# A change to a kernel

A Trainium2 kernel in raw Bass. Each change is traced through the code before it is run; then its result is given, and at the end why.

## The inputs

From the reference program:

~~~python
D_MODEL = 1024
BATCH = 1
SEQ = 256
DEPTH = 2
GROUP_WIDTH = D_MODEL // 4
N_GROUPS = 5
MIX_WIDTH = N_GROUPS * GROUP_WIDTH
POOL_WINDOWS = (2, 4, 8, 16)
POOL_CH = GROUP_WIDTH // len(POOL_WINDOWS)
CONV_WIDTH = 31
SHORT_CONV_WIDTH = 3
DIFF_HEADS = 4
DIFF_HEAD_DIM = GROUP_WIDTH // (2 * DIFF_HEADS)
MEM_HEADS = 4
MEM_HEAD_DIM = GROUP_WIDTH // MEM_HEADS
N_MEM = 256
Q_BLOCK = 128
PEER_HEADS = 8
PEER_N_KEYS = 128
PEER_N_EXPERTS = PEER_N_KEYS * PEER_N_KEYS
PEER_TOPK = 16
PEER_QUERY_DIM = 256
PEER_HALF = PEER_QUERY_DIM // 2
PEER_CHUNK = 128
EPS = 1e-6
IN_COLS = 10 * GROUP_WIDTH
IN_SPLITS = (GROUP_WIDTH, 3 * GROUP_WIDTH, 6 * GROUP_WIDTH, 9 * GROUP_WIDTH)
CHUNK = 64
N_MIXERS = 2
CONV_WIDTH_2 = 4
D_RNN = D_MODEL
LRU_BLOCKS = 8
LRU_BLOCK_W = D_RNN // LRU_BLOCKS
RG_C = 8.0
GDN_HEAD_DIM = 128
GDN_HEADS = max(4, D_MODEL // GDN_HEAD_DIM)
GDN_DK = GDN_HEAD_DIM
GDN_DV = GDN_HEAD_DIM
GDN_HK = GDN_HEADS * GDN_DK
GDN_HV = GDN_HEADS * GDN_DV
def setup_inputs(seed=0):
    out = dict(first_inputs(seed))
    for name, value in second_inputs(seed + 1).items():
        if name != "x":
            out[name + "_2"] = value
    return out
def setup_inputs(seed=0):
    import zlib
    import numpy as np
    out = dict(_drawn_inputs(seed))
    spreads = {}
    factors = {'conv_ln_g': 4.605,
     'conv_ln_b': 5.542,
     'diff_qk_norm': 3.674,
     'diff_subln': 5.76,
     'mem_norm': 3.932,
     'mem_qk_norm': 4.085,
     'norm_ffn': 7.346,
     'ada_b_2': 2.859,
     'norm_g_2': 7.913,
     'final_g_2': 8.646,
     'lru_conv_b_2': 8.0,
     'lru_gate_b_2': 24.492,
     'gdn_onorm_g_2': 32.459}
    for name, (base, spread) in spreads.items():
        noise = np.random.default_rng([zlib.crc32(name.encode()), seed]).standard_normal(out[name].shape)
        drawn = base * np.exp(spread * noise) if base else spread * noise
        out[name] = jnp.asarray(drawn.astype(out[name].dtype))
    for name, factor in factors.items():
        out[name] = (out[name] * factor).astype(out[name].dtype)
    return out
~~~

## The kernel

This version passes the check below. Parts that the changes do not touch are left out, as marked.

~~~python
import numpy as np
import concourse.bass as bass
from concourse import mybir
from contextlib import ExitStack
F32 = mybir.dt.float32
U32 = mybir.dt.uint32
F32R = mybir.dt.float32r
BF16 = mybir.dt.bfloat16
ALU = mybir.AluOpType
ACT = mybir.ActivationFunctionType
AX_X = mybir.AxisListType.X
P = 128
D = 1024
KD = D // P
T = 256
# ... lines 16 to 20 left out
NIN = 20
NPROJ = 24
KMIX = NGROUPS * GT
TAPS = 31
SHORT = 3
DH = 32
MH = 64
# ... lines 28 to 36 left out
WSIZE = KMIX * P
# ... lines 38 to 50 left out
C_PSCALE = C_QG + 4
# ... lines 52 to 54 left out
C_POOLW = C_LAM + 4 * DH
# ... lines 56 to 63 left out
NXC = X_DIST + NT * T
ORDER = [2, 3, 4, 5, 0, 1, 12, 13, 14, 15, 16, 17, 6, 7, 8, 9, 10, 11, 18, 19]
N_A, N_GATE, N_POOL, N_SH, N_SB, N_SC, N_Q, N_K, N_V, N_MQ, N_MK, N_MV = 0, 2, 4, 6, 8, 10, 12, 14, 16, 18, 20, 22
# ... lines 67 to 70 left out
N_OUT = NPROJ
N_WQ = N_OUT + KD
# ... lines 73 to 90 left out
DECODE_AT = {at + 4: h for at, h in CHOICE_AT.items()}
EXP_AT = {at + 2: h for at, h in DECODE_AT.items()}
GATES_AT = {at + 8: h for at, h in DECODE_AT.items()}
# ... lines 94 to 112 left out
    def range(self):
        low, high = min(self.nums), max(self.nums)
        assert high - low + 1 == len(self.nums)
        return range(low, high + 1)
class Region:
    def __init__(self, tensor, size):
        self.tensor, self.size, self.at = tensor, size, 0
    def __call__(self, *shape):
        n = int(np.prod(shape))
        view = self.tensor[:, self.at:self.at + n]
        self.at += n
        assert self.at <= self.size, (self.at, self.size)
# ... lines 125 to 131 left out
def first_block(nc, ctx, mem_, ins):
    nc_ps = mem_["ps"]
    xT, xr, big, wring, split, const, work = (mem_[k] for k in ("xT", "xr", "big", "wring", "split", "const", "work"))
# ... lines 135 to 149 left out
    xc = b(NXC)
# ... lines 151 to 167 left out
    inv = xc[:, X_INV:X_INV + GT * T].rearrange("p (a t) -> p a t", a=GT)
    dist = xc[:, X_DIST:X_DIST + NT * T].rearrange("p (a t) -> p a t", a=NT)
    small = b(256)
# ... lines 171 to 177 left out
    r.at = C_GROUP
# ... lines 179 to 200 left out
    r.at = KD * KD * P
# ... lines 202 to 205 left out
    rows_e = [r(ROW) for _ in range((XN_AT - r.at) // ROW)] + mem_["rows"]
# ... lines 207 to 211 left out
    sums_e = [ps_all[:, at:at + D] for at in (6 * 512, 4 * 512)]
    turns_e = [ps_all[:, at:at + D] for at in (0, 2 * 512)]
# ... lines 214 to 253 left out
        nc.vector.scalar_tensor_tensor(w_, w_, 1.0, cact, ALU.mult, ALU.mult, accum_out=cond[:, l, n:n + 1]).then_inc(s("ada_used"), 1)
    def transposes(pe, u):
# ... lines 256 to 260 left out
        for j in range(2 if u < 8 else 4):
            src = mix[:, u % 2, j * P:(j + 1) * P] if u < 8 else probs[:, u % 4, j // 2, (j % 2) * P:(j % 2 + 1) * P]
            last = nc.tensor.transpose(nc_ps[u % 2][:, j * P:(j + 1) * P], src, ident)
# ... lines 264 to 274 left out
    for l in range(LAYERS):
        with nc.Block() as block:
            @block.sync
            def _(sp):
                def load_ada(n):
                    if n >= ADA_SLOTS:
                        sp.wait_ge(s("ada_used"), n - ADA_SLOTS + 1)
                    sp.dma_start(ada[n % ADA_SLOTS], d_ada[l, n]).then_inc(s(f"ada_loaded{n % ADA_SLOTS}"), 16)
                sp.dma_start(par, d_par[l]).then_inc(s("par_loaded"), 16)
                for n in range(N_RING):
                    if n - WSLOTS in PARTED:
                        part_low_wait(sp, PARTED.index(n - WSLOTS))
                    elif n >= WSLOTS:
                        sp.wait_ge(s("w_used"), n - WSLOTS + 1)
                    src = w_source(l, n)
                    sp.dma_start(wring[:, n % WSLOTS, 0:src.shape[1]], src).then_inc(s(f"w_loaded{n % WSLOTS}"), 16)
                    if n == WSLOTS:
                        for m in WQ_AHEAD:
                            sp.dma_start(query_weights(m), d_wq[l, m]).then_inc(s("ahead_loaded"), 16)
                    if n == 0:
                        sp.dma_start(memT, d_mem).then_inc(s("mem_loaded"), 16)
                        sp.dma_start(xc, d_xc).then_inc(s("par_loaded"), 16)
                    if n == 8:
                        sp.wait_ge(s("memn_ready"), KD)
                        sp.dma_start(cact, d_c).then_inc(s("c_loaded"), 16)
# ... lines 300 to 302 left out
                    if n == N_OUT + WSLOTS - 1:
                        for j in range(ADA_SLOTS):
                            if j == 3:
                                sp.wait_ge(s("scores_ready"), 12)
                            if j == 5:
                                sp.wait_ge(s("turned"), 12)
                            load_ada(j)
                        sp.wait_ge(s("sum_diff"), 1)
                        sp.dma_start(sub[:, 0:PH], d_sub[l, 0].rearrange("p (m c) -> p m c", m=PH)).then_inc(s("sub_loaded"), 16)
                        sp.dma_start(sub[:, PH:], d_sub[l, 1].rearrange("p (m c) -> p m c", m=PH)).then_inc(s("sub_loaded"), 16)
            @block.tensor
            def _(pe):
# ... lines 315 to 317 left out
                def sums(out, src, tiles, columns=ones[:, 0:1]):
                    for tt in range(NT):
                        for i in range(tiles):
                            last = nc.tensor.matmul(out[:, tt], src[:, i, tt * P:(tt + 1) * P], columns,
# ... lines 322 to 327 left out
                def total(out, src, ready, first=0, tiles=KD, opened=True, closed=True):
                    for i in range(first, first + tiles):
                        if ready is not None:
                            pe.wait_ge(s(ready), i + 1)
                        last = nc.tensor.matmul(out, ones, src[:, i], start=(opened and i == first), stop=(closed and i == first + tiles - 1))
# ... lines 333 to 335 left out
                for n in range(NPROJ):
                    if n == NIN:
                        pe.wait_ge(s("memn_ready"), KD)
                    if n == N_CONV_MEAN:
# ... lines 340 to 342 left out
                        spread(nc_ps[6][:, T:2 * T], small[:, 4:6].rearrange("p (t c) -> p t c", t=NT)).then_inc(s("spread_mean"), 1)
# ... lines 344 to 349 left out
                    if n == N_CONV_VAR:
# ... lines 351 to 360 left out
                        spread(nc_ps[7][:, T:2 * T], small[:, 6:8].rearrange("p (t c) -> p t c", t=NT)).then_inc(s("spread_var"), 1)
                    src = xn if n < NIN else memn
                    if n not in PARTED:
                        wt = w_tile(n)[:, 0:D].rearrange("p (k c) -> p k c", k=KD)
# ... lines 365 to 375 left out
                    elif n in POSITION_MAJOR:
                        for tt in range(NT):
                            for k in range(KD):
                                last = nc.tensor.matmul(out[:, tt * P:(tt + 1) * P], src[:, k, tt * P:(tt + 1) * P], wt[:, k],
                                                        start=(k == 0), stop=(k == KD - 1))
                    else:
                        for k in range(KD):
                            if n == 0:
                                pe.wait_ge(s("xn_ready"), k + 1)
                            last = nc.tensor.matmul(out[:, 0:T], wt[:, k], src[:, k], start=(k == 0), stop=(k == KD - 1))
# ... lines 386 to 398 left out
                for u in range(12):
# ... lines 400 to 407 left out
                    for j in range(2):
                        if u < 8:
                            h, qt = u // 2, u % 2
                            rows = slice(DH * h, DH * (h + 1))
                            last = nc.tensor.matmul(out[:, j * T:(j + 1) * T], qk[rows, j, qt * P:(qt + 1) * P], qk[rows, 2 + j],
                                                    start=False, stop=True, skip_group_check=True)
                        else:
                            h = u - 8
                            rows = slice(MH * (h % 2), MH * (h % 2 + 1))
                            last = nc.tensor.matmul(out[:, j * T:(j + 1) * T], qk[rows, 4 + h // 2, j * P:(j + 1) * P],
                                                    qk[rows, 6 + h // 2], start=True, stop=True)
# ... lines 419 to 430 left out
                for a in range(2):
                    for h in range(HEADS):
                        rows = slice(MH * (h % 2), MH * (h % 2 + 1))
                        vt = proj[:, (N_V if a == 0 else N_MV) + h // 2]
                        for kt in range(NT):
                            last = nc.tensor.matmul(nc_ps[2 + a][rows, (h // 2) * T:(h // 2 + 1) * T],
# ... lines 437 to 463 left out
                for m in range(KD):
                    wt = w_tile(N_OUT + m)[:, 0:WSIZE].rearrange("p (k c) -> p k c", k=KMIX)
                    if m >= 4:
                        pe.wait_ge(s("out_added"), m - 3)
                    for i, k in enumerate(order):
                        if m == 0 and i % GT == 0:
                            pe.wait_ge(s("cat_ready"), i // (2 * GT) + 1)
                        last = nc.tensor.matmul(nc_ps[4 + m % 4][:, 0:T], wt[:, k], cat[:, k], start=(i == 0), stop=(i == KMIX - 1))
# ... lines 472 to 483 left out
                def query_tile(m):
# ... lines 485 to 488 left out
                    wt = query_weights(m).rearrange("p (k c) -> p k c", k=KD)
                    if m >= 4:
                        pe.wait_ge(s("query_kept"), m - 3)
                    for k in range(KD):
                        last = nc.tensor.matmul(query_bank(m), wt[:, k], xn[:, k], start=(k == 0), stop=(k == KD - 1))
# ... lines 494 to 497 left out
                def first_query(m, tt):
                    wt = w_tile(N_WQ + m)[:, 0:D].rearrange("p (k c) -> p k c", k=KD)
                    for k in range(KD):
                        if m == 0 and tt == 0:
                            pe.wait_ge(s("ffn_ready"), k + 1)
                        last = nc.tensor.matmul(first_query_bank(m, tt), wt[:, k], xn[:, k, tt * P:(tt + 1) * P],
# ... lines 504 to 559 left out
            def _(act):
                def root(src, dst, n, width, ready, done):
                    act.wait_ge(s(ready), 1)
                    nc.scalar.activation(dst, src, ACT.Sqrt, scale=1.0 / width, bias=eps).then_inc(s(done), 1)
                def squares(src, done, ready=None):
                    for k in range(KD):
                        if ready is not None:
                            act.wait_ge(s(ready), k + 1)
                        nc.scalar.activation(sq[:, k], src[:, k], ACT.Square).then_inc(s(done), 1)
# ... lines 569 to 581 left out
                for n in range(NPROJ):
                    if n == N_CONV_MEAN:
                        act.wait_ge(s("sum_conv"), 1)
                        nc.scalar.mul(small[:, 4:6], nc_ps[6][:, 0:2], 1.0 / GW).then_inc(s("mean_conv"), 1)
                    if n == N_CONV_VAR:
                        act.wait_ge(s("pool_out"), 1)
                        for i in range(GT):
                            last = nc.scalar.activation(cat[:, i], nc_ps[5][:, i * T:(i + 1) * T], ACT.Copy,
                                                        scale=par[:, C_PSCALE + i:C_PSCALE + i + 1])
                        last.then_inc(s("pool_kept"), 1)
                        root(nc_ps[7][:, 0:2], small[:, 6:8], 2, GW, "sum_var", "root_conv")
                        act.wait_ge(s("sum_qk"), 1)
                        qs = nc_ps[4][:, 0:NT * 24].rearrange("p (t c) -> p t c", t=NT)
                        rq = small[:, 16:16 + NT * 24].rearrange("p (t c) -> p t c", t=NT)
                        nc.scalar.activation(rq[:, :, 0:8], qs[:, :, 0:8], ACT.Sqrt, scale=1.0, bias=eps_dh)
                        nc.scalar.activation(rq[:, :, 8:16], qs[:, :, 8:16], ACT.Sqrt, scale=1.0 / DH, bias=eps)
                        nc.scalar.activation(rq[:, :, 16:20], qs[:, :, 16:20], ACT.Sqrt, scale=1.0, bias=eps_mh)
                        nc.scalar.activation(rq[:, :, 20:24], qs[:, :, 20:24], ACT.Sqrt, scale=1.0 / MH, bias=eps).then_inc(s("root_qk"), 1)
# ... lines 600 to 618 left out
                for i, g in enumerate((0, 3)):
                    last = nc.scalar.activation(rms_g[g], nc_ps[1][:, i * T:(i + 1) * T], ACT.Sqrt, scale=1.0 / GW, bias=eps)
                last.then_inc(s("root_early"), 1)
                act.wait_ge(s("conv_normed"), 1)
                for i in range(GT):
                    last = nc.scalar.activation(conv[:, 1, i], conv[:, 0, i], ACT.Silu, scale=par[:, C_LNG + i:C_LNG + i + 1],
# ... lines 625 to 627 left out
                nc.scalar.activation(small[:, 100:102], small[:, 102:104], ACT.Exp).then_inc(s("lam_exp"), 1)
                for u in range(12):
# ... lines 630 to 632 left out
                    for j in range(2):
                        c = 112 + 2 * (u % 4) + j
                        last = nc.scalar.activation(probs[:, u % 4, j], nc_ps[4 + u % 4][:, j * T:(j + 1) * T], ACT.Exp, bias=small[:, c:c + 1],
                                                    accum_out=small[:, 128 + 2 * u + j:129 + 2 * u + j])
# ... lines 637 to 653 left out
                nc.scalar.activation(small[:, 8:16], nc_ps[6][:, 0:8], ACT.Sqrt, scale=1.0 / MH, bias=eps).then_inc(s("root_sub"), 1)
                act.wait_ge(s("sum_late"), 1)
                for i, g in enumerate((1, 4)):
                    last = nc.scalar.activation(rms_g[g], nc_ps[1][:, i * T:(i + 1) * T], ACT.Sqrt, scale=1.0 / GW, bias=eps)
# ... lines 658 to 663 left out
                for tt in range(NT):
                    last = nc.scalar.activation(rstd_e[:, tt:tt + 1], nc_ps[2 + tt][:, 511:512], ACT.Sqrt, scale=1.0 / D, bias=eps)
# ... lines 666 to 678 left out
                def score_part(h, tt):
                    return nc.scalar.activation(score[:, h % 4, 2 * tt:2 * tt + 2],
                                                score_bank(h, tt).rearrange("p (a c) -> p a c", a=2),
                                                ACT.Copy, scale=rstd_e[:, tt:tt + 1])
# ... lines 683 to 689 left out
                def best_exp(h):
                    act.wait_ge(s("best_shifted"), h + 1)
                    nc.scalar.activation(ex[:, h], ex[:, h], ACT.Exp).then_inc(s("best_exp"), 1)
                def x_keep(tt):
                    act.wait_ge(s("x_turned"), tt + 1)
                    for c in range(2):
                        last = nc.scalar.activation(x_rows[:, tt, c * 512:(c + 1) * 512], sums_e[tt][:, c * 512:(c + 1) * 512],
                                                    ACT.Copy, scale=rstd_e[:, tt:tt + 1])
                    last.then_inc(s("x_kept"), 1)
                def weight(v):
# ... lines 700 to 706 left out
                    nc.scalar.activation(w, w, ACT.Copy, scale=gate[:, h, tt, a:a + 1]).then_inc(s("gated"), 1)
# ... lines 708 to 710 left out
                    nc.scalar.activation(diag[:, v % NDIAG], ident, ACT.Copy, scale=w).then_inc(s("diag_ready"), 1)
# ... lines 712 to 780 left out
            def _(dve):
# ... lines 782 to 785 left out
                def normed(dst, src, gain, rms_, ready, done):
                    dve.wait_ge(s(ready), 1)
                    for k in range(KD):
                        nc.vector.scalar_tensor_tensor(dst[:, k], src[:, k], gain[:, k:k + 1], rms_, ALU.mult, ALU.mult).then_inc(s(done), 1)
# ... lines 790 to 807 left out
                for j in range(2):
                    a = C_LAM + 2 * DH * j
                    link(nc.vector.tensor_tensor(small[:, 192:192 + DH], par[:, a:a + DH], par[:, a + DH:a + 2 * DH], ALU.mult))
                    link(nc.vector.reduce_sum(small[:, 102 + j:103 + j], small[:, 192:192 + DH], AX_X))
                dve.sem_inc(s("lam_sums"), 1)
# ... lines 813 to 815 left out
                for k in range(TAPS):
                    for i in range(GT):
# ... lines 818 to 823 left out
                        src = hpad[:, i, k:k + T]
                        if k == 0:
                            nc.vector.tensor_scalar(conv[:, 0, i], src, tap, None, ALU.mult).then_inc(s("conv_tap"), 1)
                        else:
                            dve.wait_ge(s("conv_tap"), GT * (k - 1) + i + 1)
                            nc.vector.scalar_tensor_tensor(conv[:, 0, i], src, tap, conv[:, 0, i], ALU.mult, ALU.add).then_inc(s("conv_tap"), 1)
                dve.wait_ge(s("conv_tap"), GT * TAPS)
                dve.sem_inc(s("conv_done"), 1)
                dve.wait_ge(s("short_in"), 1)
                for k in range(SHORT):
                    for i in range(GT):
                        tap = par[:, C_SCONV + i * SHORT + k:C_SCONV + i * SHORT + k + 1]
                        src = spad[:, i, k:k + T]
                        if k == 0:
                            last = nc.vector.tensor_scalar(cat[:, 3 * GT + i], src, tap, None, ALU.mult)
                        else:
                            last = nc.vector.scalar_tensor_tensor(cat[:, 3 * GT + i], src, tap, cat[:, 3 * GT + i], ALU.mult, ALU.add)
# ... lines 841 to 847 left out
                recip(small[:, 6:8], "root_conv", "rstd_conv")
# ... lines 849 to 853 left out
                link(nc.vector.reciprocal(small[:, 16:16 + NT * 24], small[:, 16:16 + NT * 24]))
                rq = small[:, 16:16 + NT * 24].rearrange("p (t c) -> p t c", t=NT)
# ... lines 856 to 862 left out
                for i in range(KD):
                    src = proj[:, N_Q + i] if i < 4 else proj[:, N_MQ + i - 4]
                    gain = par[:, C_QG + i // 2:C_QG + i // 2 + 1]
                    last = nc.vector.scalar_tensor_tensor(qk[:, i], src, gain, nc_ps[4 + i // 2][:, (i % 2) * T:(i % 2 + 1) * T],
# ... lines 867 to 869 left out
                link(nc.vector.tensor_tensor(small[:, 104:105], small[:, 101:102], small[:, 100:101], ALU.subtract))
                link(nc.vector.tensor_tensor(small[:, 104:105], small[:, 104:105], par[:, C_LINIT:C_LINIT + 1], ALU.subtract))
                def maxima(u):
# ... lines 873 to 875 left out
                    nc.vector.tensor_reduce(small[:, 112 + 2 * (u % 4):114 + 2 * (u % 4)], nc_ps[4 + u % 4][:, :].rearrange("p (j k) -> p j k", j=2),
                                            AX_X, ALU.max, negate=True).then_inc(s("max_ready"), 1)
                def combine(u):
                    dve.wait_ge(s("exp_ready"), u + 1)
                    z = small[:, 128 + 2 * u:130 + 2 * u]
                    link(nc.vector.reciprocal(z, z))
                    if u < 8:
                        if u >= 2:
                            dve.wait_ge(s("turned"), u - 1)
                        link(nc.vector.tensor_tensor(z[:, 1:2], z[:, 1:2], small[:, 104:105], ALU.mult))
# ... lines 886 to 903 left out
                link(nc.vector.reciprocal(small[:, 8:16], small[:, 8:16]))
                for tt in range(NT):
                    last = nc.vector.tensor_copy(rexp[:, tt, 0:2].rearrange("p k (h c) -> p (k h) c", h=2),
                                                 small[:, 8 + 4 * tt:12 + 4 * tt].unsqueeze(2).broadcast_to([P, 4, MH]))
                last.then_inc(s("rstd_sub"), 1)
                link(nc.vector.tensor_tensor(small[:, 105:106], par[:, C_SUBLN:C_SUBLN + 1], par[:, C_LINIT + 1:C_LINIT + 2], ALU.mult))
                dve.wait_ge(s("spread_sub"), 1)
                for i in range(GT):
                    last = nc.vector.scalar_tensor_tensor(cat[:, 2 * GT + i], cat[:, 2 * GT + i], small[:, 105:106],
# ... lines 913 to 932 left out
                def choose(a, b):
# ... lines 934 to 955 left out
                    if a is not None and at_a[-1] == NT - 1:
                        dve.sem_inc(s("score_used"), 1)
# ... lines 958 to 990 left out
                def gates(h):
                    dve.wait_ge(s("best_exp"), h + 1)
                    link(nc.vector.reduce_sum(gsum[:, h], ex[:, h], AX_X))
                    link(nc.vector.reciprocal(gsum[:, h], gsum[:, h]))
                    nc.vector.tensor_tensor(gate[:, h], ex[:, h], gsum[:, h].unsqueeze(2).broadcast_to([P, NT, TOPK]), ALU.mult).then_inc(s("gates_ready"), 1)
# ... lines 996 to 1004 left out
                def out_add(tt):
                    dve.wait_ge(s("peer_turned"), tt + 1)
                    at = xT[:, :, tt * P:(tt + 1) * P]
                    link(nc.vector.tensor_tensor(at, at, turns_e[tt].rearrange("p (a t) -> p a t", a=KD), ALU.add))
                choose((0, (0,)), None)
                choose(None, (0, (0,)))
                decode(0, (0,))
                choose((0, (1,)), None)
                choose((1, (0, 1)), (0, (1,)))
                decode(0, (1,))
                gates(0)
                for v in range(UNITS):
                    dot(v)
                    if v in CHOICE_AT:
                        h = CHOICE_AT[v]
                        choose((h + 1, (0, 1)) if h + 1 < PH else None, (h, (0, 1)))
                    if v in DECODE_AT:
                        decode(DECODE_AT[v], (0, 1))
                    if v in GATES_AT:
                        gates(GATES_AT[v])
                    if v == ADD_FIRST_AT:
                        out_add(0)
                out_add(1)
        nc.all_engine_barrier(sems_to_clear=s.range())
LH = 8
CTAPS = 4
RG_C = 8.0
R2 = 5
NPAIR = LH * NT
GRP = 4
LEVELS = (1, 2, 4, 8, 16, 32, 64)
KBANKS = ((4, 5, 6), (7, 0, 1))
Q_NORM = 0
Q_FINAL = Q_NORM + 2 * KD
Q_ADAB = Q_FINAL + KD
Q_LCW = Q_ADAB + 2 * 3 * KD
Q_LCB = Q_LCW + LH * CTAPS
Q_LGB = Q_LCB + LH
Q_LAM = Q_LGB + 2 * LH
Q_GCW = Q_LAM + LH
Q_ONORM = Q_GCW + 3 * LH * CTAPS
Q_ALOG = Q_ONORM + 1
Q_DT = Q_ALOG + LH
NPAR2 = Q_DT + LH
M_TRI, M_LEVEL = 0, P
NMASK = P + len(LEVELS) * P
def softplus_in(nc, dve, link, s, z, w):
    link(nc.vector.tensor_scalar(w[0], z, -1.0, None, ALU.mult))
    link(nc.vector.tensor_tensor(w[0], w[0], z, ALU.min))
    dve.sem_inc(s("sp_in"), 1)
def softplus_out(nc, dve, link, s, out, z, w):
    dve.wait_ge(s("sp_exp"), 1)
    link(nc.vector.tensor_scalar(w[1], w[0], 2.0, None, ALU.add))
    link(nc.vector.reciprocal(w[1], w[1]))
    link(nc.vector.tensor_tensor(w[1], w[1], w[0], ALU.mult))
    link(nc.vector.tensor_tensor(w[2], w[1], w[1], ALU.mult))
    link(nc.vector.tensor_scalar(w[3], w[2], 1.0 / 19, 1.0 / 17, ALU.mult, ALU.add))
    for n in (15, 13, 11, 9, 7, 5, 3, 1):
        link(nc.vector.tensor_tensor(w[3], w[3], w[2], ALU.mult))
        link(nc.vector.tensor_scalar(w[3], w[3], 1.0 / n, None, ALU.add))
    link(nc.vector.tensor_tensor(w[3], w[3], w[1], ALU.mult))
    link(nc.vector.tensor_scalar(w[1], z, 0.0, None, ALU.max))
    link(nc.vector.scalar_tensor_tensor(out, w[3], 2.0, w[1], ALU.mult, ALU.add))
def lru_layer(nc, ctx, m, d_in, d_gate, d_out, d_par):
    ps, xT, big, const, par, cond, ring, split, xr = (m[k] for k in ("ps", "xT", "big", "const", "par2", "cond", "ring2", "split", "xr"))
    s = Sems(nc, ctx, "r_")
    ones, ident, eps = const[:, K_ONES:K_ONES + P], const[:, K_IDENT:K_IDENT + P], const[:, K_EPS:K_EPS + 1]
    b = Region(big, NK * T)
    sq = b(KD, T)
    xn = b(KD, T)
    xpad = b(LH, T + CTAPS - 1)
    xc = b(LH, T)
    zs = b(LH, T)
    rt = b(LH, T)
    it = b(LH, T)
    at = b(LH, T)
    th = b(LH, T)
    hs = b(LH, T)
    rms = b(T)
    small = b(128)
    sp = small[:, 8:16]
# ... lines 1086 to 1093 stand in the diff
        @block.sync
# ... lines 1095 to 1105 stand in the diff
            def tile_of(n):
                pe.wait_ge(s(f"loaded{n % R2}"), 16 * (n // R2 + 1))
                return ring[n % R2].rearrange("p (k c) -> p k c", k=KD)
            def gates(n):
# ... lines 1110 to 1119 stand in the diff
                    pe.wait_ge(s("kept"), n - 3)
                if n < FIRST:
                    wt = tile_of(n)
                    for k in range(KD):
                        pe.wait_ge(s("xn_ready"), k + 1)
                        last = nc.tensor.matmul(ps[n % 4][:, 0:T], wt[:, k], xn[:, k], start=(k == 0), stop=(k == KD - 1))
# ... lines 1126 to 1137 stand in the diff
                    pe.wait_ge(s("x_added"), mm - 3)
                for k in range(KD):
                    if mm == 0 and k % (LH // 2) == 0:
                        pe.wait_ge(s("y_ready"), k // (LH // 2) + 1)
                    last = nc.tensor.matmul(ps[mm % 4][:, 0:T], wt[:, k], hs[:, k], start=(k == 0), stop=(k == KD - 1))
                last.then_inc(s("used"), 1)
        @block.scalar
        def _(act):
            norm_act(nc, act, s, ps[4][:, 0:T], sq, xT, rms, eps)
            modulate_act(nc, act, s, xn, cd)
            for n in range(FIRST, FIRST + SPLITS):
                chunk_high(nc, act, s, split, ring, n, FIRST)
            act.wait_ge(s("sp_in"), 1)
            nc.scalar.activation(w4[0], w4[0], ACT.Exp).then_inc(s("sp_exp"), 1)
            act.wait_ge(s("pads"), 1)
            def gates_keep(n):
                for g in range(2):
                    i = 2 * n + g
                    act.wait_ge(s("gates"), i + 1)
# ... lines 1157 to 1162 stand in the diff
                    tap = Q_LCW + n * CTAPS + CTAPS - 1
                    nc.scalar.activation(xc[:, n], ps[n % 4][:, 0:T], ACT.Identity, scale=par[:, tap:tap + 1],
                                         bias=par[:, Q_LCB + n:Q_LCB + n + 1]).then_inc(s("kept"), 1)
                else:
# ... lines 1167 to 1186 stand in the diff
            nc.gpsimd.memset(xpad[:, :, 0:CTAPS - 1], 0.0).then_inc(s("pads"), 1)
            for i in range(2):
                v = slice(i * (LH // 2), (i + 1) * (LH // 2))
                pool.wait_ge(s("gates_kept"), (i + 1) * LH)
                nc.gpsimd.tensor_tensor(it[:, v], it[:, v], xc[:, v], ALU.mult).then_inc(s("ix_ready"), 1)
        @block.vector
        def _(dve):
            link = Link(dve, s("dve_link"))
            dve.wait_ge(s("par_loaded"), 16)
            link(nc.vector.tensor_tensor(cond[:, :, :], cond[:, :, :], par[:, Q_ADAB:Q_ADAB + 6 * KD].rearrange("p (l c) -> p l c", l=2), ALU.add))
            dve.sem_inc(s("cond_ready"), 1)
            norm_dve(nc, dve, link, s, rms, xT, xn, gain, par[:, Q_NORM:Q_NORM + KD], cd)
            x_parts(nc, dve, s, xr, xn)
            link(nc.vector.tensor_scalar(small[:, 24:32], par[:, Q_LAM:Q_LAM + LH], -1.0, None, ALU.mult))
            softplus_in(nc, dve, link, s, small[:, 24:32], w4)
            for n in range(FIRST, NIN2):
# ... lines 1203 to 1212 stand in the diff
                dve.wait_ge(s("a_ready"), n + 2)
                v = slice(n, n + 2)
                link(nc.vector.tensor_tensor(hs[:, v], at[:, v], at[:, v], ALU.mult))
                nc.vector.scalar_tensor_tensor(flat(th[:, v]), flat(hs[:, v]), 1.0, flat(th[:, v]), ALU.add, ALU.mult).then_inc(s("m2_ready"), 1)
            for i, v in enumerate(halves):
                dve.wait_ge(s("mult_ready"), i + 1)
                dve.wait_ge(s("ix_ready"), i + 1)
                link(nc.vector.tensor_tensor(th[:, v], th[:, v], it[:, v], ALU.mult))
                for n in range(i * HL, (i + 1) * HL):
                    last = nc.vector.tensor_tensor_scan(hs[:, n], at[:, n], th[:, n], 0.0, ALU.mult, ALU.add)
                link(last)
                dve.wait_ge(s("z_ready"), i + 1)
                nc.vector.tensor_tensor(hs[:, v], hs[:, v], zs[:, v], ALU.mult).then_inc(s("y_ready"), 1)
            for mm in range(KD):
                dve.wait_ge(s("used"), N_O + mm + 1)
                nc.vector.scalar_tensor_tensor(xT[:, mm], ps[mm % 4][:, 0:T], cd[:, 2 * KD + mm:2 * KD + mm + 1], xT[:, mm],
                                               ALU.mult, ALU.add).then_inc(s("x_added"), 1)
    nc.all_engine_barrier(sems_to_clear=s.range())
def flat(v):
    return v.rearrange("p a b -> p (a b)")
def causal_conv(nc, dve, s, n0, src, dst, par, at):
    dve.wait_ge(s("kept"), n0 + 2)
    taps = CTAPS - 1
    for j in range(taps):
        for n in (n0, n0 + 1):
            tap = par[:, at + n * CTAPS + j:at + n * CTAPS + j + 1]
            if j > 0:
                dve.wait_ge(s("convolved_tap"), n0 * taps + 2 * j + (n - n0) - 1)
            nc.vector.scalar_tensor_tensor(dst[:, n], src[:, n, j:j + T], tap, dst[:, n], ALU.mult, ALU.add).then_inc(s("convolved_tap"), 1)
    for i in range(2):
        dve.wait_ge(s("convolved_tap"), (n0 + 2) * taps - 1 + i)
        dve.sem_inc(s("convolved"), 1)
def chunk_high(nc, act, s, split, ring, n, first=0):
    act.wait_ge(s(f"loaded{n % R2}"), 16 * (n // R2 + 1))
    if n - first >= SPLITS:
        act.wait_ge(s("used"), n - SPLITS + 1)
    nc.scalar.copy(split[:, n % SPLITS, 0], ring[n % R2]).then_inc(s("hi_done"), 1)
def chunk_low(nc, dve, s, split, ring, n, first=0):
    dve.wait_ge(s("hi_done"), n - first + 1)
    nc.vector.tensor_tensor(split[:, n % SPLITS, 1], ring[n % R2], split[:, n % SPLITS, 0].bitcast(F32), ALU.subtract).then_inc(s("lo_done"), 1)
def chunk_product(nc, pe, s, out, split, xr, n, first=0):
    pe.wait_ge(s("lo_done"), n - first + 1)
    for k in range(KD):
        if n == first:
            pe.wait_ge(s("x_parts"), k + 1)
        for a, x in ((0, 0), (0, 1), (1, 0)):
            last = nc.tensor.matmul(out, split[:, n % SPLITS, a, k * P:(k + 1) * P], xr[:, x, k],
                                    start=(k == 0 and a == 0 and x == 0), stop=(k == KD - 1 and a == 1))
    return last
def x_parts(nc, dve, s, xr, xn):
    for k in range(KD):
        dve.wait_ge(s("xn_ready"), k + 1)
        nc.vector.tensor_copy(xr[:, 0, k], xn[:, k]).then_inc(s("x_high"), 1)
    for k in range(KD):
        dve.wait_ge(s("x_high"), k + 1)
        nc.vector.tensor_tensor(xr[:, 1, k], xn[:, k], xr[:, 0, k].bitcast(F32), ALU.subtract).then_inc(s("x_parts"), 1)
def norm_pe(nc, pe, s, out, sq, ones):
    for k in range(KD):
        pe.wait_ge(s("sq_x"), k + 1)
        last = nc.tensor.matmul(out, ones, sq[:, k], start=(k == 0), stop=(k == KD - 1))
    last.then_inc(s("sum_x"), 1)
def norm_act(nc, act, s, total, sq, xT, rms, eps):
    for k in range(KD):
        nc.scalar.activation(sq[:, k], xT[:, k], ACT.Square).then_inc(s("sq_x"), 1)
    act.wait_ge(s("sum_x"), 1)
    nc.scalar.activation(rms, total, ACT.Sqrt, scale=1.0 / D, bias=eps).then_inc(s("root_x"), 1)
def modulate_act(nc, act, s, xn, cd):
    act.wait_ge(s("cond_ready"), 1)
    for k in range(KD):
        act.wait_ge(s("scaled"), k + 1)
        nc.scalar.activation(xn[:, k], xn[:, k], ACT.Identity, bias=cd[:, k:k + 1]).then_inc(s("xn_ready"), 1)
def norm_dve(nc, dve, link, s, rms, xT, dst, gain, g, cd):
    link(nc.vector.scalar_tensor_tensor(gain, cd[:, KD:2 * KD], 1.0, g, ALU.add, ALU.mult))
    dve.wait_ge(s("root_x"), 1)
    link(nc.vector.reciprocal(rms, rms))
    for k in range(KD):
        nc.vector.scalar_tensor_tensor(dst[:, k], xT[:, k], gain[:, k:k + 1], rms, ALU.mult, ALU.mult).then_inc(s("scaled"), 1)
def gdn_layer(nc, ctx, m, d_in, d_ab, d_out, d_mask, out):
    ps, xT, big, const, par, cond, ring, split, xr = (m[k] for k in ("ps", "xT", "big", "const", "par2", "cond", "ring2", "split", "xr"))
    s = Sems(nc, ctx, "g_")
# ... lines 1293 to 1296 left out
    at_pad = b.at
    pad = b(3 * LH, T + CTAPS - 1)
    end_pad = b.at
# ... lines 1300 to 1302 left out
    b2.at = at_pad
# ... lines 1304 to 1318 left out
    small = m["small2"]
# ... lines 1320 to 1323 left out
    def cols(i):
        return small[:, 16 * i:16 * (i + 1)].rearrange("p (t h) -> p t h", t=NT)
    ab, bb, gg, gc, rk, rq, rb, gl, kb_s, kd_s = (cols(i) for i in range(1, 11))
    w4 = [small[:, 176 + 16 * j:192 + 16 * j].rearrange("p (t h) -> p t h", t=NT) for j in range(4)]
    gain = small[:, 240:248]
# ... lines 1329 to 1333 left out
    NQ = 4 * LH
# ... lines 1335 to 1338 left out
    with nc.Block() as block:
        @block.sync
        def _(sy):
            sy.dma_start(wab, d_ab.rearrange("p (k c) -> p k c", k=KD)).then_inc(s("ab_loaded"), 16)
            for n in range(N_END):
                if n >= R2:
                    sy.wait_ge(s("lo_done" if n - R2 < NQ else "used"), n - R2 + 1)
                src = d_in[n] if n < NQ else d_out[n - NQ]
                sy.dma_start(ring[n % R2], src).then_inc(s(f"loaded{n % R2}"), 16)
                if n == R2 - 1:
                    sy.dma_start(mask, d_mask).then_inc(s("mask_loaded"), 16)
            for k in range(KD):
                sy.wait_ge(s("scaled"), KD + k + 1)
                sy.dma_start(out[:, k], xn[:, k]).then_inc(s("stored"), 16)
            sy.wait_ge(s("stored"), 16 * KD)
        @block.tensor
        def _(pe):
            def tile_of(n):
                pe.wait_ge(s(f"loaded{n % R2}"), 16 * (n // R2 + 1))
                return ring[n % R2].rearrange("p (k c) -> p k c", k=KD)
# ... lines 1359 to 1369 left out
            for n in range(NQ):
                if n >= 4:
                    pe.wait_ge(s("kept"), n - 3)
                chunk_product(nc, pe, s, ps[n % 4][:, 0:T], split, xr, n).then_inc(s("used"), 1)
# ... lines 1374 to 1386 left out
            pe.wait_ge(s("kept"), NQ)
# ... lines 1388 to 1393 left out
            for q in range(NG):
                kk, rows, kq = (ps[i] for i in KBANKS[q % 2])
# ... lines 1396 to 1400 left out
                for j in range(GRP):
# ... lines 1402 to 1404 left out
                    last = nc.tensor.matmul(rows[:, j * P:(j + 1) * P], rb[:, tt, h:h + 1].broadcast_to([P, P]), ident, start=True, stop=True)
# ... lines 1406 to 1498 left out
            for mm in range(KD):
                wt = tile_of(NQ + mm)
                if mm >= 4:
                    pe.wait_ge(s("x_added"), mm - 3)
                for k in range(KD):
                    last = nc.tensor.matmul(ps[4 + mm % 4][:, 0:T], wt[:, k], oT[:, k], start=(k == 0), stop=(k == KD - 1))
                last.then_inc(s("used"), 1)
# ... lines 1506 to 1509 left out
        def _(act):
# ... lines 1511 to 1515 left out
            nc.scalar.activation(w4[0], w4[0], ACT.Exp).then_inc(s("sp_exp"), 1)
            nc.scalar.activation(small[:, 248:256], par[:, Q_ALOG:Q_ALOG + LH], ACT.Exp).then_inc(s("alog_exp"), 1)
# ... lines 1518 to 1521 left out
            for n in range(NQ):
                act.wait_ge(s("used"), n + 1)
                if n < 3 * LH:
                    nc.scalar.copy(pad[:, n, CTAPS - 1:], ps[n % 4][:, 0:T])
                    tap = Q_GCW + n * CTAPS + CTAPS - 1
                    nc.scalar.activation(qkv[:, n], ps[n % 4][:, 0:T], ACT.Copy, scale=par[:, tap:tap + 1]).then_inc(s("kept"), 1)
                else:
                    nc.scalar.activation(zs[:, n - 3 * LH], ps[n % 4][:, 0:T], ACT.Silu).then_inc(s("kept"), 1)
# ... lines 1530 to 1545 left out
            nc.scalar.activation(gl, gl, ACT.Exp)
            nc.scalar.activation(kb_s, gc, ACT.Exp).then_inc(s("gl_exp"), 1)
            for q in range(NG):
                act.wait_ge(s("dec_in"), q + 1)
                nc.scalar.activation(grp(dec, q), grp(dec, q), ACT.Exp)
                for j in range(2):
                    h = 2 * q + j
                    last = nc.scalar.activation(eg[:, h], ps[q][:, (2 * j + 1) * P:(2 * j + 2) * P], ACT.Exp)
                last.then_inc(s("dec_ready"), 1)
            for q in range(NG):
                act.wait_ge(s("kv_turned"), q + 1)
                for j in range(GRP):
# ... lines 1558 to 1561 left out
                    kk, scale = (kdec, kd_s) if tt == 0 else (kbg, kb_s)
                    last = nc.scalar.activation(kk[:, h], ps[2 * (q % 2)][:, j * P:(j + 1) * P], ACT.Copy, scale=scale[:, tt, h:h + 1])
# ... lines 1564 to 1578 left out
            for q in range(NG):
                act.wait_ge(s("o_done"), q + 1)
                src = ps[q][:, :].rearrange("p (h t) -> p h t", h=2)
                nc.scalar.copy(oT[:, 2 * q:2 * q + 2], src)
                last = nc.scalar.activation(osq[:, 2 * q:2 * q + 2], src, ACT.Square)
# ... lines 1584 to 1590 left out
            nc.scalar.activation(rms, ps[0][:, 0:T], ACT.Sqrt, scale=1.0 / D, bias=eps).then_inc(s("root_f"), 1)
# ... lines 1592 to 1606 left out
        def _(dve):
            link = Link(dve, s("dve_link"))
            dve.sem_inc(s("cond_ready"), 1)
# ... lines 1610 to 1618 left out
            dve.sem_inc(s("ab_kept"), 1)
            softplus_in(nc, dve, link, s, ab, w4)
            for n in range(2, NQ):
# ... lines 1622 to 1624 left out
                if n == 3 * LH + 2:
                    softplus_out(nc, dve, link, s, gg, ab, w4)
                    dve.wait_ge(s("alog_exp"), 1)
                    for tt in range(NT):
                        last = nc.vector.scalar_tensor_tensor(gg[:, tt], gg[:, tt], -1.0, small[:, 248:256], ALU.mult, ALU.mult)
# ... lines 1630 to 1645 left out
            dve.sem_inc(s("gl_in"), 1)
# ... lines 1647 to 1654 left out
            dve.sem_inc(s("kb_ready"), 1)
            for q in range(NG):
                dve.wait_ge(s("dec_ready"), q + 1)
                dve.sem_inc(s("g_used"), 1)
# ... lines 1659 to 1664 left out
                dve.sem_inc(s("aT_ready"), 1)
                dve.sem_inc(s("kk_used"), 1)
# ... lines 1667 to 1671 left out
                dve.sem_inc(s("kq_used"), 1)
# ... lines 1673 to 1702 left out
            dve.sem_inc(s("ms_in"), 1)
# ... lines 1704 to 1712 left out
            for mm in range(KD):
                dve.wait_ge(s("used"), NQ + mm + 1)
# ... lines 1715 to 1721 left out
def build(nc, a, out):
    ctx = ExitStack()
    with ctx:
        def sb(name, size, dt=F32):
            return ctx.enter_context(nc.sbuf_tensor(name, [P, size], dt))
        m = {"big": sb("big", NK * T), "wring_": sb("weight_ring", WSLOTS * WSIZE + P * 2), "const": sb("constants", NKEEP),
             "work": sb("work", 4 * T), "xT_": sb("x_t", KD * T)}
        m["wring"] = m["wring_"][:, 0:WSLOTS * WSIZE].rearrange("p (s c) -> p s c", s=WSLOTS)
        m["xr"] = sb("x_parts", 2 * KD * T, F32R)[:, :].rearrange("p (a k t) -> p a k t", a=2, k=KD)
        m["rows"] = [sb(f"expert_rows{i}", ROW)[:, :] for i in range(2)]
# ... lines 1732 to 1742 left out
        with nc.Block() as block:
            @block.sync
            def _(sp):
                sp.dma_start(m["xT"], a["x"]).then_inc(loaded, 16)
                sp.dma_start(m["const"][:, 0:NCONST], a["const"]).then_inc(loaded, 16)
                sp.wait_ge(loaded, 32)
        with ExitStack() as part:
            first_block(nc, part, m, [a[k] for k in ("w_in", "w_kv", "w_out", "wq", "sub", "par", "xc", "mem", "experts", "ada", "c")])
# ... lines 1751 to 1762 left out
def constants():
# ... lines 1764 to 1772 left out
    for g, w in enumerate(POOL_WINDOWS):
        n = np.clip(t + w // 2, 0, T) - np.clip(t - w // 2, 0, T)
        rows = slice(64 * (g % 2), 64 * (g % 2 + 1))
        x[rows, X_INV + (g // 2) * T:X_INV + (g // 2 + 1) * T] = 1.0 / n
# ... lines 1777 to 1779 left out
def layout(i):
# ... lines 1781 to 1785 left out
    a["const"], a["xc"] = constants()
# ... lines 1787 to 1799 left out
    for name, at, taps in (("conv_dw", C_CONV, TAPS), ("sconv_w", C_SCONV, SHORT)):
        w = f[name].transpose(0, 2, 1).reshape(L, GT, P, taps).transpose(0, 2, 1, 3)
        p[:, :, at:at + GT * taps] = w.reshape(L, P, GT * taps)
# ... lines 1803 to 1814 left out
    for g in range(4):
        rows = slice(64 * (g % 2), 64 * (g % 2 + 1))
        at = C_POOLW + (g // 2) * P + 64 * (g % 2)
        p[:, rows, at:at + 64] = f["pool_w"][:, g]
# ... lines 1819 to 1862 left out
~~~

## The check

Each version is built for the chip and then run in the instruction-level simulator with its race detector on. The run must end, and the outputs must be finite and agree with the reference within bounds. A version can fail by a data race, a semaphore race, a deadlock, NaN or inf, wrong values, a read of memory that it has not written, or a refusal by the build. The simulator fills memory that was never written with NaN and refuses most reads of bytes that still belong to an earlier tile.

## Change 1, to the kernel above

~~~diff
--- before.py
+++ after.py
@@ -1086,8 +1086,9 @@
     w4 = [small[:, 32 + 8 * j:40 + 8 * j] for j in range(4)]
     gain = small[:, 64:72]
     NIN2 = 2 * LH
-    N_G, N_O = NIN2, NIN2 + 2
-    FIRST = 2
+    N_O = NIN2
+    FIRST, GATES_AT, RATES_AT = 2, 6, 14
+    gate_w = m["rows"][0].rearrange("p (g k c) -> p g k c", g=2, k=KD)
     N_END = N_O + KD
     cd = cond[:, 0]
     with nc.Block() as block:
@@ -1095,11 +1096,14 @@
         def _(sy):
             sy.dma_start(par, d_par).then_inc(s("par_loaded"), 16)
             for n in range(N_END):
+                if n == 4:
+                    for g in range(2):
+                        sy.dma_start(gate_w[:, g], d_gate[g].rearrange("p (k c) -> p k c", k=KD)).then_inc(s("gate_loaded"), 16)
                 if FIRST <= n - R2 < NIN2:
                     sy.wait_ge(s("lo_done"), n - R2 - FIRST + 1)
                 elif n >= R2:
                     sy.wait_ge(s("used"), n - R2 + 1)
-                src = d_in[n] if n < N_G else d_gate[n - N_G] if n < N_O else d_out[n - N_O]
+                src = d_in[n] if n < N_O else d_out[n - N_O]
                 sy.dma_start(ring[n % R2], src).then_inc(s(f"loaded{n % R2}"), 16)
         @block.tensor
         def _(pe):
@@ -1110,10 +1114,11 @@
                 pe.wait_ge(s("convolved"), n + 1)
                 for g in range(2):
                     i = 2 * n + g
-                    wt = tile_of(N_G + g)
+                    if i == 0:
+                        pe.wait_ge(s("gate_loaded"), 32)
                     if i >= 4:
                         pe.wait_ge(s("gates_kept"), i - 3)
-                    nc.tensor.matmul(ps[4 + i % 4][:, 0:T], wt[:, n], xc[:, n], start=True, stop=True).then_inc(s("gates"), 1)
+                    nc.tensor.matmul(ps[4 + i % 4][:, 0:T], gate_w[:, g, n], xc[:, n], start=True, stop=True).then_inc(s("gates"), 1)
             norm_pe(nc, pe, s, ps[4][:, 0:T], sq, ones)
             for n in range(NIN2):
                 if n >= 4:
@@ -1126,12 +1131,9 @@
                     last.then_inc(s("used"), 1)
                 else:
                     chunk_product(nc, pe, s, ps[n % 4][:, 0:T], split, xr, n, FIRST).then_inc(s("used"), 1)
-                if n >= LH + 1:
-                    gates(n - LH - 1)
-            gates(LH - 1)
+                if GATES_AT <= n < GATES_AT + LH:
+                    gates(n - GATES_AT)
             pe.wait_ge(s("kept"), NIN2)
-            pe.wait_ge(s("gates"), 2 * LH)
-            pe.sem_inc(s("used"), 2)
             for mm in range(KD):
                 wt = tile_of(N_O + mm)
                 if mm >= 4:
@@ -1157,6 +1159,12 @@
                     nc.scalar.activation((rt, it)[g][:, n], ps[4 + i % 4][:, 0:T], ACT.Sigmoid,
                                          bias=par[:, Q_LGB + g * LH + n:Q_LGB + g * LH + n + 1]).then_inc(s("gates_kept"), 1)
             for n in range(NIN2):
+                if n == RATES_AT:
+                    act.wait_ge(s("sp_ready"), 1)
+                    act.wait_ge(s("gates_kept"), 2 * LH)
+                    for i in range(LH):
+                        nc.scalar.activation(at[:, i], rt[:, i], ACT.Exp, scale=small[:, 8 + i:9 + i])
+                        nc.scalar.activation(th[:, i], rt[:, i], ACT.Tanh, scale=small[:, 16 + i:17 + i]).then_inc(s("a_ready"), 1)
                 act.wait_ge(s("used"), n + 1)
                 if n < LH:
                     nc.scalar.copy(xpad[:, n, CTAPS - 1:], ps[n % 4][:, 0:T])
@@ -1167,20 +1175,15 @@
                     nc.scalar.copy(zs[:, n - LH], ps[n % 4][:, 0:T]).then_inc(s("kept"), 1)
                 if FIRST + SPLITS <= n + SPLITS < NIN2:
                     chunk_high(nc, act, s, split, ring, n + SPLITS, FIRST)
-                if n >= LH + 1:
-                    gates_keep(n - LH - 1)
-            gates_keep(LH - 1)
-            act.wait_ge(s("sp_ready"), 1)
-            act.wait_ge(s("gates_kept"), 2 * LH)
-            for n in range(LH):
-                nc.scalar.activation(at[:, n], rt[:, n], ACT.Exp, scale=small[:, 8 + n:9 + n])
-                nc.scalar.activation(th[:, n], rt[:, n], ACT.Tanh, scale=small[:, 16 + n:17 + n]).then_inc(s("a_ready"), 1)
+                if GATES_AT <= n < GATES_AT + LH:
+                    gates_keep(n - GATES_AT)
             for i in range(2):
                 v = slice(i * (LH // 2), (i + 1) * (LH // 2))
                 act.wait_ge(s("m2_ready"), (i + 1) * (LH // 4))
                 nc.scalar.activation(th[:, v], th[:, v], ACT.Sqrt).then_inc(s("mult_ready"), 1)
             for i in range(2):
                 v = slice(i * (LH // 2), (i + 1) * (LH // 2))
+                act.wait_ge(s("kept"), NIN2)
                 nc.scalar.activation(zs[:, v], zs[:, v], ACT.Silu).then_inc(s("z_ready"), 1)
         @block.gpsimd
         def _(pool):
@@ -1203,10 +1206,11 @@
                 chunk_low(nc, dve, s, split, ring, n, FIRST)
                 if n >= 4 and n % 2 == 0 and n - 4 < LH:
                     causal_conv(nc, dve, s, n - 4, xpad, xc, par, Q_LCW)
-            softplus_out(nc, dve, link, s, sp, small[:, 24:32], w4)
-            link(nc.vector.tensor_scalar(small[:, 16:24], sp, RG_C, None, ALU.mult))
-            link(nc.vector.tensor_scalar(sp, sp, -RG_C, None, ALU.mult))
-            dve.sem_inc(s("sp_ready"), 1)
+                if n == RATES_AT - 2:
+                    softplus_out(nc, dve, link, s, sp, small[:, 24:32], w4)
+                    link(nc.vector.tensor_scalar(small[:, 16:24], sp, RG_C, None, ALU.mult))
+                    link(nc.vector.tensor_scalar(sp, sp, -RG_C, None, ALU.mult))
+                    dve.sem_inc(s("sp_ready"), 1)
             HL = LH // 2
             halves = [slice(i * HL, (i + 1) * HL) for i in range(2)]
             for n in range(0, LH, 2):
~~~

### Trace

1. The hunks in order.
- Setup: `N_O` becomes 16, `N_G` goes, and `GATES_AT, RATES_AT = 6, 14` are added. `gate_w` is a view of `m["rows"][0]` as (g, k, c).
- Sync: at n=4 two DMAs fill `gate_w` and increment `gate_loaded`. The ring source skips the gate tiles, so the stream is 24 tiles long.
- PE `gates`: the weight comes from `gate_w[:, g, n]`, after `gate_loaded` 32. Banks 4..7 are used.
- PE loop: gates run after products 6..13. The tail `gates(LH - 1)`, the wait on `gates` and `sem_inc(used, 2)` go.
- Act: the Exp/Tanh block moves to n=14, `gates_keep` runs at 6..13, and a `kept` wait stands before Silu.
- DVE: `softplus_out` and the two scalings move to n=12.

2. Does `gate_w` have the right size and a legal shape? The view has g=2, k=8 and c=ROW/16. The matmul needs c=128, hence ROW=2048. The definition of `ROW` is left out. `d_gate[g]` was formerly copied to a whole ring slot viewed as `(k c)` with k=KD, so it is 1024 wide, and its rearrangement gives [128, 8, 128]. An expert row holding two vectors of D=1024 would fit exactly, but no printed line confirms it. `sb` defaults to F32, the dtype of the old operand path, and the stationary slice is 128 columns at partition 0.

3. Who else owns those bytes? `rows[0]` is its own `sb("expert_rows0")`, outside `big`, so no `Region` view overlaps it. The first block uses it in `rows_e`, and that block ends with `nc.all_engine_barrier`. The printed LRU lines name it only here. Lines 1732 to 1742 are left out, and an alias made there cannot be seen. The first read is `gates(0)`, i=0, after `pe.wait_ge(s("gate_loaded"), 32)`. Two DMAs of 16 each make 32 only when both have all their increments, so partial counts cannot satisfy it; the Trainium skill's DMA page says only the full count means landed. Later gate matmuls follow that wait on the same queue.

4. Ring counts with the shortened stream. n=5 waits `used` 1 and n=6 waits `used` 2. n=7 waits `lo_done` 1 (tile 2). n=20 waits `lo_done` 20-5-2+1=14, which is tile 15, the last chunk. n=21 replaces tile 16 and waits `used` 17. PE increments `used` once per n for 16, and then mm=0 gives 17. n=23 waits 19, after mm=2. The DVE reads with `used` at N_O+mm+1 = 17+mm, which is the count after output tile mm. `tile_of(16+mm)` matches the DMA index, so removing the artificial +2 agrees with N_O dropping by two.

5. Could `gates` on PE at n=6 deadlock against the DVE? `gates(0)` needs `convolved` 1. The DVE runs `causal_conv(0)` at its n=4, needing `kept` 2 and `lo_done` progress to tile 4. Product 6 itself waits `lo_done` 5, which is `chunk_low(6)`, later than that convolution. Middle trip: `gates(2)` at PE n=8 needs `convolved` 3, given by the DVE at n=6, needing `kept` 4. PE has already passed product 7 and act can reach it. Last: `gates(7)` at n=13 needs 8, given at DVE n=10 with `kept` 8. The high parts needed for DVE tile n are issued by act at n minus SPLITS, or in the prologue, so none needs a PE step after the blocked one. SPLITS is not printed, but any value from 1 up leaves that direction intact.

6. Act and PE through banks 4..7. i=4 at PE n=8 waits `gates_kept` 1. Act produces it in `gates_keep(0)` after its n=6, which needs `used` 7 and `gates` 1, both already issued by PE. i=15 waits 12: pairs through n=5 kept, at act n=11, needing `used` 12. PE at n=13 is past that. Bank 4+i%4 is then always released before rewriting. Bank 4 also held the norm total. PE reaches `gates(0)` after waiting `xn_ready`, which follows `scaled`, which follows `root_x`, the increment of the activation that read bank 4. Products stay on 0..3, so no bank is shared in flight.

7. Rates at act n=14. `sp_ready` comes from DVE n=12 after `chunk_low(12)` and the softplus chain. Its `sp_exp` is issued by act before the loop, and `chunk_high(12)` was issued at act 12-SPLITS, before 14. So the wait is finite. The wait for `gates_kept` 16 is met by `gates_keep(7)` at act n=13, so all of `rt` has landed. `at`, `th`, `rt` are separate Region pieces. `small[:, 8:24]` is finished through `link` before the `sem_inc`. Is the stall harmful to `kept`? PE n=15 waits `kept` 12, already counted, and n=14 waits 11. DVE needs `hi_done` 14 for tile 15; even if act issues that after the rates, the rates do not depend on it.

8. Consumers of the moved writes. DVE waits `a_ready` n+2 after its loop. Each increment sits on the Tanh after its Exp on act, a queue that the Trainium skill's PSUM page calls strict FIFO, so the pairs come up in index order. `hs` has no earlier printed reader. `th` goes act, DVE (`m2_ready`), act Sqrt (`mult_ready`), DVE, with a semaphore at each change.

9. Does Silu read `zs` before its copies finish? Formerly the `gates_kept` wait came after all copies. Now it comes before the copies for n=14 and 15. The new `act.wait_ge(s("kept"), NIN2)` closes it: eight increments for xc plus eight for `zs` are 16, each on completion.

10. GpSimd multiplies `it` by `xc` after `gates_kept` 8 and then 16. Those count tiles 0..3 and 0..7. PE waited `convolved` before each gate matmul and `gates` came before each sigmoid, so `xc` is final and PE has read it. The multiply writes `it` only, so the earlier timing does not hurt.

11. Removed waits. The wait on `gates` 16 protected the gate ring slots being handed back through `used`; there are none now. Output products use banks 0..3 after `kept` 16. The local name `GATES_AT` is a function local, so the module dict that the first block uses is untouched.

12. The riskiest new access is the read of `gate_w`, closed by `pe.wait_ge(s("gate_loaded"), 32)`, with the unprinted `ROW` and possible alias remaining as doubt. The next is the Silu read, closed by the `kept` wait. No printed line gives a race, cycle or wrong count. The forecast is that the version passes.

Verdict before the run: it passes the check (chance of passing: 88 in 100).

### Result

The version passed the check. It also gave the right result on a Trainium2 chip.

## Why change 1 passed

A near version failed with a data race:

~~~text
RaceCondition: Single-core race (core 0)
READ(big) without proper synchronization with prior op WRITE(big) which is Activation instruction #1991, but this READ is only synchronized with Activation instructions through #1990.
Prior Instruction I-15036 : ACT TensorCopy wait:S[r_used]>=15 out=[dt.float32@big_set+9752:[[32768, 128], [1, 256]]] in=[dt.float32@banks_set+1024:[[4096, 128], [1, 256]]]  update:S[r_kept]++1
Current Instruction I-15044 : ACT Activation out=[dt.float32@big_set+9240:[[32768, 128], [1, 1024]]] in=[dt.float32@big_set+9240:[[32768, 128], [1, 1024]], 0, 1, 0] func=ActivationFunctionType.Silu  update:S[r_z_ready]++1
~~~

From that version to this one:

~~~diff
--- before.py
+++ after.py
@@ -1184,4 +1184,5 @@
             for i in range(2):
                 v = slice(i * (LH // 2), (i + 1) * (LH // 2))
+                act.wait_ge(s("kept"), NIN2)
                 nc.scalar.activation(zs[:, v], zs[:, v], ACT.Silu).then_inc(s("z_ready"), 1)
         @block.gpsimd
~~~

The easiest break was the in-place Silu on `zs`. The change moves the Exp/Tanh block, with its `gates_kept` wait, to `n == RATES_AT`, that is 14. Before, it stood after every `zs` copy, so `m2_ready`, which depends on the last Tanh through the DVE, also implied that the copies were finished. Now the copies for n=14 and n=15 follow it.

The near version lacks only `act.wait_ge(s("kept"), NIN2)`. In its message the write at 9752 waits `S[r_used]>=15`, so it is the n=14 copy. By the printed Region sizes `zs` starts at 8216; 9752 is `zs[:, 6]`, and 9240 with 1024 elements is `zs[:, 4:8]`, the second Silu. Synchronization reached only #1990, likely the last Tanh, and the copy is #1991. The first Silu needs only n=8 to 11, which the earlier order covers.

The added wait asks for all 16 `kept` increments: eight from the `xc` writes and eight from the copies. The rule comes from the message: a later Activation instruction needs synchronization with the earlier one that wrote its input. The gate weights are covered separately by `pe.wait_ge(s("gate_loaded"), 32)`.

The trace in hindsight. Step 9 decided the case: it found that the `gates_kept` wait now precedes the copies for n=14 and 15, and closed the read with the `kept` wait, 8+8=16. The counts in steps 4 to 7 recount correctly, among them `used` 17 for n=21, `lo_done` 14 for n=20 and `gates_kept` 12 for i=15.

Step 12 ranks the `gate_w` read above the Silu read; the near run shows that the Silu wait is indispensable. Steps 2 and 3 rested on the left-out `ROW` and on a possible alias in left-out lines; the pass settles that the view builds with the right size and that its bytes hold the right weights when read.

To carry over. When a block of ScalarE work with its waits is moved earlier past instructions that write a buffer, check whether a later same-engine reader of that buffer relied on those waits, and count that the semaphore it now waits on covers the last writer.
